# A change to a kernel

A Trainium2 kernel in Tile for eight cores. Each change is traced through the code before it is run; then its result is given, and at the end why.

## The inputs

From the reference program:

~~~python
D_MODEL = 1024
BATCH = 1
SEQ = 512
DEPTH = 2
HEAD_DIM = 64
ROPE_THETA = 10000.0
GRID_W = 64
EPS = 1e-6
NEG_INF = -1e30
A_HEADS = 8
A_KV_HEADS = 2
A_BLOCK = 128
LRU_WIDTH = 512
LRU_BLOCKS = 8
LRU_BLOCK_W = LRU_WIDTH // LRU_BLOCKS
LRU_C = 8.0
CONV_W = 4
CONV_LEFT = 2
C_HEADS = 8
C_KV_HEADS = 2
C_HALF_WINDOW = 128
C_BLOCK = 128
D_PATTERNS = ((128, 1), (512, 4), (2048, 16))
D_GROUPS = 3
D_HEADS = 4
D_BLOCK = 64
N_BRANCH = 4
MLP_HIDDEN = 4 * D_MODEL
IN_SIZES = (
    A_HEADS * HEAD_DIM, A_KV_HEADS * HEAD_DIM, A_KV_HEADS * HEAD_DIM,
    LRU_WIDTH, LRU_WIDTH,
    C_HEADS * HEAD_DIM, C_KV_HEADS * HEAD_DIM, C_KV_HEADS * HEAD_DIM,
    D_GROUPS * D_HEADS * HEAD_DIM, D_GROUPS * D_HEADS * HEAD_DIM, D_GROUPS * D_HEADS * HEAD_DIM,
    N_BRANCH * D_MODEL,
)
N_IN = sum(IN_SIZES)
kernel_name = "hybrid_parallel_gated_encoder"
_drawn_inputs = setup_float32
def setup_float32(seed: int = 0) -> dict:
    key = jax.random.key(0)
    ks = jax.random.split(key, 20)
    f32 = jnp.float32
    def nrm(k, shape, scale):
        return jax.random.normal(k, shape, f32) * scale
    a0 = jax.random.uniform(ks[9], (DEPTH, 2, LRU_WIDTH), f32, 0.9, 0.999)
    p = a0 ** (1.0 / LRU_C)
    lru_lambda = jnp.log(p) - jnp.log1p(-p)
    return {
        "x": nrm(ks[0], (BATCH, SEQ, D_MODEL), 1.0),
        "norm_mix_g": 1.0 + nrm(ks[1], (DEPTH, D_MODEL), 0.02),
        "w_in": nrm(ks[2], (DEPTH, D_MODEL, N_IN), D_MODEL ** -0.5),
        "gate_bias": nrm(ks[3], (DEPTH, N_BRANCH, D_MODEL), 0.02),
        "qk_norm_g": 1.0 + nrm(ks[4], (DEPTH, 2, HEAD_DIM), 0.02),
        "conv_w": nrm(ks[5], (DEPTH, CONV_W, LRU_WIDTH), CONV_W ** -0.5),
        "conv_b": nrm(ks[6], (DEPTH, LRU_WIDTH), 0.02),
        "lru_gate_w": nrm(ks[7], (DEPTH, 2, 2, LRU_BLOCKS, LRU_BLOCK_W, LRU_BLOCK_W), LRU_BLOCK_W ** -0.5),
        "lru_gate_b": nrm(ks[8], (DEPTH, 2, 2, LRU_WIDTH), 0.02),
        "lru_lambda": lru_lambda,
        "sink_logit": nrm(ks[10], (DEPTH, C_HEADS), 1.0),
        "w_proj_a": nrm(ks[11], (DEPTH, A_HEADS * HEAD_DIM, D_MODEL), (A_HEADS * HEAD_DIM) ** -0.5),
        "w_proj_b": nrm(ks[12], (DEPTH, LRU_WIDTH, D_MODEL), LRU_WIDTH ** -0.5),
        "w_proj_c": nrm(ks[13], (DEPTH, C_HEADS * HEAD_DIM, D_MODEL), (C_HEADS * HEAD_DIM) ** -0.5),
        "w_proj_d": nrm(ks[14], (DEPTH, D_HEADS * HEAD_DIM, D_MODEL), (D_HEADS * HEAD_DIM) ** -0.5),
        "w_out": nrm(ks[15], (DEPTH, D_MODEL, D_MODEL), D_MODEL ** -0.5),
        "norm_mlp_g": 1.0 + nrm(ks[16], (DEPTH, D_MODEL), 0.02),
        "w_mlp1": nrm(ks[17], (DEPTH, D_MODEL, MLP_HIDDEN), D_MODEL ** -0.5),
        "w_mlp2": nrm(ks[18], (DEPTH, MLP_HIDDEN, D_MODEL), MLP_HIDDEN ** -0.5),
        "norm_final_g": 1.0 + nrm(ks[19], (D_MODEL,), 0.02),
    }
def setup_float32(seed=0):
    import zlib
    import numpy as np
    out = dict(_drawn_inputs(seed))
    spreads = {}
    factors = {'gate_bias': 8.0,
     'qk_norm_g': 8.0,
     'lru_gate_b': 8.0,
     'sink_logit': 8.0,
     'norm_final_g': 2.871}
    for name, (base, spread) in spreads.items():
        noise = np.random.default_rng([zlib.crc32(name.encode()), seed]).standard_normal(out[name].shape)
        drawn = base * np.exp(spread * noise) if base else spread * noise
        out[name] = __import__('jax').numpy.asarray(drawn.astype(out[name].dtype))
    for name, factor in factors.items():
        out[name] = (out[name] * factor).astype(out[name].dtype)
    return out
def setup_inputs():
    return {k: jnp.asarray(v).astype(jnp.bfloat16) for k, v in setup_float32(0).items()}
~~~

## The kernel

This version passes the check below. Parts that the changes do not touch are left out, as marked.

~~~python
import numpy as np
import ml_dtypes
import concourse.bass as bass
from concourse import mybir
BF = mybir.dt.bfloat16
F32 = mybir.dt.float32
ALU = mybir.AluOpType
AF = mybir.ActivationFunctionType
AX = mybir.AxisListType
GROUPS = [list(range(8))]
CORES = ("core_a", "core_b", "hbm")
NEG = -1e30
# ... lines 13 to 33 left out
def _rope(pos, dim):
    inv = 10000.0 ** (-np.arange(0, dim, 2, dtype=np.float64) / dim)
    ang = pos.astype(np.float64)[:, None] * inv[None, :]
    return np.cos(ang).T, np.sin(ang).T
def _tables():
    t = np.arange(512)
    rc, rs = _rope(t // 64, 32)
    cc, cs = _rope(t % 64, 32)
    sc, ss = _rope(t, 64)
    a_c = np.concatenate([rc, rc, cc, cc], 0)
    a_s = np.concatenate([rs, rs, cs, cs], 0)
    s_c = np.concatenate([sc, sc], 0)
    s_s = np.concatenate([ss, ss], 0)
    def qk(c, s):
        return np.stack([np.concatenate([c * 0.125, c], 0), np.concatenate([s * 0.125, s], 0)], 1)
# ... lines 49 to 55 stand in the diff
        tt = np.concatenate([4 * i + q, 4 * i + 2 + q])
        pc, ps = s_c[:, tt], s_s[:, tt]
        c2, s2 = np.concatenate([pc, pc], 0), np.concatenate([ps, ps], 0)
        par.append(np.stack([c2 * 0.125, s2 * 0.125, c2, s2], 1))
    out["tab_d"] = np.stack(par, 0)
    def rot(kind):
        m = np.zeros((64, 64))
# ... lines 63 to 70 left out
    eye2 = np.eye(2)
    i2 = np.zeros((128, 128))
# ... lines 73 to 88 left out
    dd = i[:, None] - i[None, :]
# ... lines 90 to 92 left out
def kernel(tc, ins, outs):
# ... lines 94 to 96 left out
    V, S, G, T = nc.vector, nc.scalar, nc.gpsimd, nc.tensor
    tabs = {}
    for k, v in _tables().items():
        dt = np.float32 if k == "tab_a" else ml_dtypes.bfloat16
        tabs[k] = nc.inline_tensor(np.ascontiguousarray(v.astype(dt)), name=k)
    cpool = tc.tile_pool(name="const", bufs=1)
    wpool = tc.tile_pool(name="weights", bufs=1)
    apool = tc.tile_pool(name="acts", bufs=1)
# ... lines 105 to 108 left out
    with cpool as cp, wpool as wp, apool as ap, pmm as pm, pbig as pb, order:
        def ct(shape, dt, name):
            return cp.tile(list(shape), dt, name=name)
        def mm(shape=(128, 512), dt=F32, name="mm"):
            return pm.tile(list(shape), dt, name=name, tag="mm")
        def big():
            return pb.tile([128, 2, 512], F32, name="sbig", tag="sbig")
        def at(shape, dt, name, tag=None, bufs=None):
            return ap.tile(list(shape), dt, name=name, tag=tag or name, **({"bufs": bufs} if bufs else {}))
        def dep(later, first):
            tc.add_manual_dep(later.ins, first.ins.name, mybir.DependencyInfo(
# ... lines 120 to 124 left out
        mats = ct([128, 6, 128], BF, "mats")
        S.dma_start(out=mats[:], in_=tabs["mats"][:, :, :])
        gmix = ct([128, 2, 512], BF, "gmix")
        for h in range(2):
            nc.sync.dma_start(out=gmix[64 * h:64 * h + 64, :, :],
                              in_=ins["norm_mix_g"][:, 512 * h:512 * h + 512].unsqueeze(0).broadcast_to([64, 2, 512]))
        ident, _, blk, i2, _, r_s = (mats[:, j, :] for j in range(6))
        W = []
        w_in = ins["w_in"]
        for l in range(2):
            W.append({
                "in": wp.tile([128, 8, 1600], BF, name=f"win{l}"),
                "ab": wp.tile([128, 8, 128], BF, name=f"wab{l}"),
                "cd": wp.tile([128, 8, 128], BF, name=f"wcd{l}"),
            })
        hd, kv, dh, gd = pid * 64, (pid // 4) * 64, (pid // 2) * 64, pid * 128
        GATE = [(1088 + 128 * b, 128, 4864 + 1024 * b, gd) for b in range(4)]
        WIN = [
# ... lines 143 to 151 stand in the diff
        pend = []
        def queue_in(l, a=0, b=None):
            wv = w_in[l].rearrange("(k p) c -> p k c", p=128)
            for dst, n, base, step in WIN[a:b]:
                pend.append((W[l]["in"][:, :, dst:dst + n], wv[:, :, bass.ds(step + base, n)]))
        def queue_proj(l):
            for key, lo, nm in (("ab", 0, "w_proj_a"), ("ab", 64, "w_proj_b"), ("cd", 0, "w_proj_c")):
                pend.append((W[l][key][lo:lo + 64, :, :], ins[nm][l].rearrange("(r p) c -> p r c", p=64)))
            pend.append((W[l]["cd"][64:128, 0:4, :], ins["w_proj_d"][l].rearrange("(r p) c -> p r c", p=64)))
        def queue_rest(l):
# ... lines 162 to 164 left out
            for t, nm, step in ((wo, "w_out", 2), (w1, "w_mlp1", 4), (w2, "w_mlp2", 2)):
                src = ins[nm][l].rearrange("(k p) c -> p k c", p=128)
                for k in range(0, t.shape[1], step):
                    pend.append((t[:, k:k + step, :], src[:, k:k + step, :]))
            W[l].update(wo=wo, w1=w1, w2=w2)
        def load(n, after=None):
            for j in range(min(n, len(pend))):
                dst, src = pend.pop(0)
                d = nc.sync.dma_start(out=dst, in_=src)
                if after is not None and j == 0:
                    dep(d, after)
        ident32 = ct([128, 128], F32, "ident32")
        V.tensor_copy(ident32[:], mats[:, 0, :])
        pair = ct([128, 128], F32, "pair")
        V.tensor_copy(pair[:], mats[:, 1, :])
        vraw = ct([NVEC, 128], BF, "vraw")
        V.memset(vraw[:], 0.0)
        vec = ct([128, NVEC], F32, "vec")
        def vload(key, off, n, src, lo=0, hi=128):
            r0 = VEC[key] + off
            pend.append((vraw[r0:r0 + n, lo:hi], src))
        def vecs(key, n):
            return vec[:, VEC[key]:VEC[key] + n]
# ... lines 188 to 193 stand in the diff
            for d in range(2):
                vload("lgb", 2 * l, 2, ins["lru_gate_b"][l, d], 64 * d, 64 * d + 64)
        vload("lam", 0, 2, ins["lru_lambda"].rearrange("l d c -> l (d c)"))
# ... lines 197 to 207 stand in the diff
        msk0 = ct([128, 2, 512], BF, "msk0")
        msk12 = ct([128, 4, 128], BF, "msk12")
        sinkr = ct([128, 2], BF, "sinkr")
        pend.append((tab_c[:], tabs["tab_c"][:, :, :]))
        for l in range(2):
            for d in range(2):
                pend.append((gw[:, l, :, d, :], ins["lru_gate_w"][l, d, :, 0].rearrange("g c e -> c g e")))
        pend.append((tab_a[:], tabs["tab_a"][:, :, :]))
# ... lines 216 to 222 stand in the diff
        pend.append((msk0[:], tabs["mask_0"][bass.ds(par, 1)].rearrange("o p b t -> p (o b) t")))
        pend.append((msk12[:], tabs["mask_12"][:, :, :]))
        queue_in(0, 18)
        phase1 = len(pend)
        queue_proj(0)
        queue_rest(0)
        queue_in(1)
        queue_proj(1)
        def col(val, name):
            t = ct([128, 1], F32, name)
            V.memset(t[:], val)
            return t
# ... lines 235 to 241 stand in the diff
        sink = ct([128, 2], F32, "sink")
        lgbh = ct([128, 4], F32, "lgbh")
# ... lines 244 to 250 stand in the diff
            T.transpose(pv[:], vraw[:], mats[0:NVEC, 0, 0:NVEC])
            V.tensor_copy(vec[:], pv[:])
            V.tensor_copy(ra[:], mats[:, 4, :])
            V.tensor_scalar(lgbh[:], vecs("lgb", 4), 0.5, None, op0=ALU.mult)
            V.tensor_scalar(gbh[:], vecs("gbias", 8), 0.5, None, op0=ALU.mult)
            lam = vecs("lam", 2)
            spa = at([128, 2], F32, "spa")
            spb = at([128, 2], F32, "spb")
            S.activation(spa[:], lam, AF.Abs)
            S.activation(spa[:], spa[:], AF.Exp, scale=-1.0)
            S.activation(spa[:], spa[:], AF.Ln, bias=1.0)
            V.tensor_scalar(spb[:], lam, -1.0, 0.0, op0=ALU.mult, op1=ALU.max)
            V.tensor_tensor(spa[:], spa[:], spb[:], op=ALU.add)
# ... lines 264 to 272 stand in the diff
                incs = []
                for j, (dst, src, kw) in enumerate(parts):
                    incs.append(cc.remote_dma_broadcast_einops(dst, src, remote_sem=cc.sems[j], **kw))
                for j, (dst, src, kw) in enumerate(parts):
                    cc.wait_inc(cc.sems[j], incs[j], acquire=[dst])
        def warm(n):
            ps = mm(name="warm")
            for _ in range(n):
                T.matmul(ps[:], ident, gmix[:, 0, :], start=True, stop=True)
        REP = dict(repeat="R p f -> S p R f")
        REPK = dict(repeat="R p k t -> S p k R t")
        HALF = (slice(0, 256), slice(256, 512))
        KO = [(c, i, 4 * (i // 2) + 2 * c + i % 2) for c in range(2) for i in range(4)]
        def sumsq(x, parts):
            ssq = at([128, 2], F32, "ssq")
            for c, sl in enumerate(parts):
                junk = at([128, 512], BF, "junk", tag="sq")
                S.activation(junk[:, sl], x[:, sl], AF.Square, accum_out=ssq[:, c:c + 1])
            ps = mm((128, 1), F32, "ps_ssq")
# ... lines 292 to 294 left out
        def rstd_of(x, parts=HALF):
            ps = sumsq(x, parts)
# ... lines 297 to 304 left out
        def mix_gather(l, x):
# ... lines 306 to 311 left out
            pt = mm((128, 4, 128), F32, "pt")
# ... lines 313 to 316 left out
            hn = [at([128, 4, 8, 64], BF, f"hn{c}") for c in range(2)]
# ... lines 318 to 320 left out
            mark = V.tensor_copy(v4(hi[0][:]), hq(pt, 0))
# ... lines 322 to 332 left out
        def mlp_gather(l):
            pt = mm((128, 4, 128), F32, "pt")
# ... lines 335 to 337 left out
            hn = [at([128, 4, 8, 64], BF, f"hn{c}") for c in range(2)]
# ... lines 339 to 344 left out
            ps = sumsq(xres, HALF)
# ... lines 346 to 351 left out
        L, R = slice(0, 64), slice(64, 128)
        def layer(l, x):
            win, wab, wcd = W[l]["in"], W[l]["ab"], W[l]["cd"]
            hn, hl, mark = mix_gather(l, x)
# ... lines 356 to 359 left out
            def pace(n, ins_):
                load(n, ins_)
            def proj(c0, n, name, src=None):
                ps = mm((n, 512), F32, name)
                for c, i, k in KO:
                    T.matmul(ps[:], win[:, k, c0:c0 + n], hn[c][:, i, :], start=(c == 0 and i == 0), stop=(c == 1 and i == 3))
                return ps
            def proj_par(c0, n, name):
                ps = mm((n, 256), F32, name)
                for c, i, k in KO:
                    mv = hn[c][:, i, :].rearrange("p (i b q) -> p q b i", b=2, q=2)[:, bass.ds(ppar, 1)].rearrange("p q b i -> p (q b) i")
                    T.matmul(ps[:], win[:, k, c0:c0 + n], mv, start=(c == 0 and i == 0), stop=(c == 1 and i == 3))
                return ps
            def accum(ps, c0, src, cs, first, last, n=128):
                for c in cs:
                    for i in range(4):
                        k = 4 * (i // 2) + 2 * c + i % 2
                        T.matmul(ps[:], win[:, k, c0:c0 + n], src[c][:, i, :], start=(first and c == 0 and i == 0), stop=(last and c == 1 and i == 3))
            bxy, qkc = mm(name="bxy"), mm(name="qkc")
            accum(bxy, 256, hn, (0,), True, False)
# ... lines 380 to 386 stand in the diff
            gy = y2
            G.tensor_tensor(y2[R], yv[R], yv[R], op=ALU.mult)
            G.tensor_scalar(y2[R], y2[R], 0.044715, 1.0, op0=ALU.mult, op1=ALU.add)
            G.tensor_tensor(y2[R], y2[R], yv[R], op=ALU.mult)
            def rope(ps, cs, sn, outs_):
                n, f = ps.shape[0], ps.shape[1]
                t = at([n, f], BF, "re", bufs=2)
                S.activation(t[:], ps[:], AF.Copy)
                a1 = at([n, f], BF, "rope1", bufs=2)
                G.tensor_tensor(a1[:], t[:], cs, op=ALU.mult)
                def turn():
                    pr = mm((n, f), F32, "rot")
                    T.matmul(pr[:], r_s[0:n, 0:n], t[:], start=True, stop=True)
                    def fin():
                        a2_ = at([n, f], BF, "rope2")
                        V.tensor_tensor(a2_[:], pr[:], sn, op=ALU.mult)
                        res = []
                        for nm, sl in outs_:
                            o = at([sl.stop - sl.start, f], BF, nm)
                            V.tensor_tensor(o[:], a1[sl, :], a2_[sl, :], op=ALU.add)
                            res.append(o)
                        return res
# ... lines 409 to 423 stand in the diff
                T.matmul(psg[:], gw[:, l, g].rearrange("p d e -> p (d e)"), xc[0:64, :], start=True, stop=True)
# ... lines 425 to 467 stand in the diff
                d = at([128, n, 128], BF, name)
# ... lines 469 to 506 stand in the diff
            S.activation(ka[R], t1[R], AF.Copy)
            S.activation(qa[L], t1[L], AF.Copy)
# ... lines 509 to 523 stand in the diff
            nma = at([128, 4], F32, "nma")
            pa = at([128, 4, 512], BF, "pa")
            la = at([128, 4], F32, "la")
            sa = []
            for n2 in range(2):
                sp = big()
                sa.append(sp)
                h2_ = slice(2 * n2, 2 * n2 + 2)
                for u_ in range(2):
                    ns = slice(256 * n2 + 128 * u_, 256 * n2 + 128 * u_ + 128)
                    T.matmul(sp[:, u_, :], qa[:, ns], ka[:], start=True, stop=False)
# ... lines 535 to 575 stand in the diff
                    S.activation(pct[:, n, 0:m], pt[:, 0:m], AF.Copy)
            def val_c(n):
                kbs = kbs_of(n)
                for j, kb in enumerate(kbs):
# ... lines 580 to 601 stand in the diff
            for b in range(2):
                bs = slice(128 * b, 128 * b + 128)
                for g in range(2):
                    gs = slice(64 * g, 64 * g + 64)
# ... lines 606 to 627 stand in the diff
                if n % 2:
# ... lines 629 to 647 stand in the diff
                for kb in range(4):
# ... lines 649 to 662 stand in the diff
                    T.matmul(pod[R, b, :], v12[:, b, 64 * g:64 * g + 64], pd1[:, b, g, :], start=(g == 0), stop=False)
                for kb in range(4):
                    T.matmul(pod[R, b, I0[kb]:I0[kb] + 64], vs[:, kb, 2, :], pd0[:, kb, b, :], start=False, stop=(kb == 3))
            yd = at([128, 256], BF, "yd", tag="vt")
            V.tensor_copy(yd[R, :], pod[R].rearrange("p b i -> p (b i)"))
            psh = mm(name="hsum")
# ... lines 669 to 680 stand in the diff
                (ycd[L], yc[:], REP),
                (yab[L], ya[:], REP),
                (ycd[R, :, 0:256], yd[R, :], REP),
                (yab[R], yb[R, :], REP),
            ])
            mt = at([128, 4, 512], BF, "mt", tag="pa")
            def merge(pairs):
                ps = {b: mm(name="pj") for b in pairs}
                for r in range(8):
                    for b in pairs:
                        wt, yt = (wab, yab) if b < 2 else (wcd, ycd)
                        s = (L, R, L, R)[b]
                        if b < 3:
                            T.matmul(ps[b][:], wt[s, r, :], yt[s, r, :], start=(r == 0), stop=(r == 7))
                        elif r < 4:
                            mv = yt[s, 2 * r:2 * r + 2, 0:256].rearrange("p q (b i) -> p i b q", b=2)
                            T.matmul(ps[b][:], wt[s, r, :], mv, start=(r == 0), stop=(r == 3))
                for b in pairs:
                    V.scalar_tensor_tensor(mt[:, b, :], gt[:, b, :], 1.0, ps[b][:], op0=ALU.add, op1=ALU.mult)
# ... lines 700 to 709 stand in the diff
            a2a = dict(rearrange="R p S f -> S p R f")
            exchange([mr[:]], [(mr[:], mg[:].rearrange("p (s f) -> p s f", s=8), a2a)])
            pso = mm(name="pso")
            wo = W[l]["wo"]
            for r in range(8):
                for hh in range(2):
                    T.matmul(pso[64 * hh:64 * hh + 64, :], mr[:, r, :], wo[:, r, 512 * hh:512 * hh + 512], start=(r == 0), stop=(r == 7))
            V.scalar_tensor_tensor(xres[:], pso[:], 0.5, xres[:], op0=ALU.mult, op1=ALU.add)
            if l == 1:
                load(100)
                gfin16 = at([128, 512], BF, "gfin16", tag="kl")
                W[1]["gfin"] = gfin16
                for h in range(2):
                    nc.sync.dma_start(out=gfin16[64 * h:64 * h + 64, :],
                                      in_=ins["norm_final_g"][512 * h:512 * h + 512].unsqueeze(0).broadcast_to([64, 512]))
            h2, r2 = mlp_gather(l)
            w1, w2 = W[l]["w1"], W[l]["w2"]
            hid = at([128, 4, 512], BF, "hid", tag="pat")
            pm1 = [mm(name="m1") for _ in range(4)]
            for c in range(2):
                for j in range(4):
                    for i in range(4):
# ... lines 732 to 740 stand in the diff
            for c in range(2):
                ms, mrv = msb[:, c], mrb[:, c]
                for s2 in range(4):
                    ps = mm((128, 2, 256), F32, "m2")
                    for u_ in range(2):
                        t0 = 64 * (2 * s2 + u_)
                        for j in range(4):
                            for hh in range(2):
                                o = 512 * hh + 256 * c
                                T.matmul(ps[64 * hh:64 * hh + 64, u_, :], hid[:, j, t0:t0 + 64], w2[:, j, o:o + 256], start=(j == 0), stop=(j == 3))
                    if s2 % 2:
                        mark = V.tensor_copy(ms[:, 2 * s2:2 * s2 + 2, :], ps[:])
                    else:
                        mark = S.activation(ms[:, 2 * s2:2 * s2 + 2, :], ps[:], AF.Copy)
                    pace(1, mark)
                parts.append((mrv, ms, a2a))
# ... lines 757 to 767 left out
        fin = at([128, 512], BF, "fin", tag="mg")
# ... lines 769 to 775 left out
~~~

## The check

Each version is built for the chip and then run in the instruction-level simulator with its race detector on. The run must end, and the outputs must be finite and agree with the reference within bounds. A version can fail by a data race, a semaphore race, a deadlock, NaN or inf, wrong values, a read of memory that it has not written, or a refusal by the build. The simulator fills memory that was never written with NaN and refuses most reads of bytes that still belong to an earlier tile. Tile gives a tile its slot at its first write; tiles of one tag take their slots in the order in which the code first writes them, while other ready work may be reordered; a deadlock over slots is found when the kernel is built.

## Change 1, to the kernel above

~~~diff
--- before.py
+++ after.py
@@ -49,7 +49,9 @@
     out = {}
     out["tab_a"] = qk(a_c, a_s)
     out["tab_c"] = qk(s_c, s_s)
-    out["tab_k0"] = np.stack([s_c, s_s], 1)
+    kc_ = np.concatenate([sc, sc], 0).T.reshape(4, 128, 64)
+    ks_ = np.concatenate([-ss, ss], 0).T.reshape(4, 128, 64)
+    out["tab_k0"] = np.stack([kc_, ks_], 0).transpose(2, 0, 1, 3)
     i = np.arange(128)
     par = []
     for q in range(2):
@@ -143,9 +145,9 @@
             (256, 64, 768, hd), (320, 64, 1280, hd),
             (128, 64, 1792, hd), (192, 64, 2304, kv),
             (0, 64, 0, hd), (64, 64, 512, kv), GATE[0],
-            (640, 64, 3328, dh),
+            (576, 64, 3328, dh),
             (384, 64, 640, kv), (448, 64, 2432, kv), (512, 64, 4096, dh),
-            (576, 64, 2560, dh), (704, 64, 2816, dh), (768, 64, 3072, dh),
+            (640, 64, 2560, dh), (704, 64, 2816, dh), (768, 64, 3072, dh),
             (832, 64, 3584, dh), (896, 64, 3840, dh),
             (960, 64, 4352, dh), (1024, 64, 4608, dh), GATE[1], GATE[2], GATE[3],
         ]
@@ -188,6 +190,7 @@
         queue_in(0, 0, 2)
         vload("qkg", 0, 2, ins["qk_norm_g"].rearrange("l j d -> l (j d)"))
         vload("convw", 0, 8, ins["conv_w"].rearrange("l j c -> (l j) c"), 0, 64)
+        vload("convw", 0, 8, ins["conv_w"].rearrange("l j c -> (l j) c"), 64, 128)
         vload("convb", 0, 2, ins["conv_b"][:, :], 0, 64)
         vload("convb", 0, 2, ins["conv_b"][:, :], 64, 128)
         for l in range(2):
@@ -197,11 +200,11 @@
         vload("gbias", 0, 8, ins["gate_bias"].rearrange("l b c -> (l b) c"))
         vload("gnorm", 0, 16, ins["norm_mlp_g"].rearrange("l (k c) -> (l k) c", c=128))
         queue_in(0, 2, 7)
-        load(18)
+        load(19)
         gw = ct([64, 2, 2, 2, 64], BF, "gw")
         tab_a = ct([128, 2, 512], F32, "tab_a")
         tab_c = ct([128, 2, 512], BF, "tab_c")
-        tk0 = ct([64, 2, 512], BF, "tk0")
+        tk0 = ct([128, 2, 4, 64], BF, "tk0")
         par = pid % 2
         td = ct([128, 4, 256], BF, "td")
         mskc = ct([128, 640], BF, "mskc")
@@ -216,7 +219,7 @@
         queue_in(0, 7, 8)
         pend.append((mskc[:], tabs["mask_c"][:, :]))
         queue_in(0, 8, 11)
-        pend.append((tk0[:], tabs["tab_k0"][:, :, :]))
+        pend.append((tk0[:], tabs["tab_k0"][:, :, :, :]))
         pend.append((sinkr[:], ins["sink_logit"].rearrange("l o -> o l").broadcast_to([128, 2])))
         pend.append((td[:], tabs["tab_d"][bass.ds(par, 1)].rearrange("o p a t -> p (o a) t")))
         queue_in(0, 11, 18)
@@ -235,7 +238,7 @@
         tiny = col(1e-30, "tiny")
         lnhalf = col(float(np.log(0.5)), "lnhalf")
         epsc = col(EPS, "epsc")
-        xpad = ct([64, 516], BF, "xpad")
+        xpad = ct([128, 516], BF, "xpad")
         V.memset(xpad[:], 0.0)
         ppar = T.partition_id() % 2
         ra = ct([128, 128], F32, "ra")
@@ -244,7 +247,7 @@
         gbh = ct([128, 8], F32, "gbh")
         sp4 = ct([128, 2], F32, "sp4")
         sp4n = ct([128, 2], F32, "sp4n")
-        dg = ct([64, 2, 4, 128], BF, "dg")
+        dg = ct([128, 2, 2, 128], BF, "dg")
         convw, convb, qkg = vecs("convw", 8), vecs("convb", 2), vecs("qkg", 2)
         def derive():
             pv = mm((128, NVEC), BF, "pv")
@@ -264,9 +267,11 @@
             V.tensor_scalar(sp4[:], spa[:], 4.0, None, op0=ALU.mult)
             V.tensor_scalar(sp4n[:], spa[:], -4.0, None, op0=ALU.mult)
             for l in range(2):
-                for j in range(4):
-                    w = convw[0:64, 4 * l + j:4 * l + j + 1]
-                    V.tensor_scalar(dg[:, l, j, 0:64], mats[0:64, 0, 0:64], w, None, op0=ALU.mult)
+                for j in range(2):
+                    for s_ in range(2):
+                        p_ = slice(64 * s_, 64 * s_ + 64)
+                        w = convw[p_, 4 * l + j + 2 * s_:4 * l + j + 2 * s_ + 1]
+                        V.tensor_scalar(dg[p_, l, j, 0:64], mats[p_, 0, p_], w, None, op0=ALU.mult)
                     V.tensor_copy(dg[:, l, j, 64:128], dg[:, l, j, 0:64])
         def exchange(dst_all, parts):
             with tc.collective(replica_groups=GROUPS, shared_outs=dst_all, sems=len(parts)) as cc:
@@ -380,7 +385,8 @@
             accum(qkc, 128, hn, (0,), True, False)
             accum(bxy, 256, hn, (1,), False, True)
             accum(qkc, 128, hn, (1,), False, True)
-            S.activation(xpad[:, 2:514], bxy[0:64, :], AF.Copy)
+            S.activation(xpad[L, 2:514], bxy[L, :], AF.Copy)
+            V.tensor_copy(xpad[R, 0:512], bxy[L, :])
             yv = at([128, 512], BF, "yv")
             S.activation(yv[R, :], bxy[R, :], AF.Copy)
             y2 = at([128, 512], BF, "y2")
@@ -409,15 +415,14 @@
                     return fin
                 return turn
             psc = mm(name="conv")
-            for t in range(4):
-                T.matmul(psc[:], dg[:, l, t, :], xpad[:, t:t + 512], start=(t == 0), stop=(t == 3))
+            for t in range(2):
+                T.matmul(psc[:], dg[:, l, t, :], xpad[:, t:t + 512], start=(t == 0), stop=(t == 1))
             turn = rope(qkc, tab_c[:, 0, :], tab_c[:, 1, :], [("qc", L), ("kc", R)])
             xc = at([128, 512], BF, "xc")
             S.activation(xc[:], psc[:], AF.Identity, bias=convb[:, l:l + 1])
-            fin = turn()
             psa = mm(name="qka")
             accum(psa, 0, hn, (0, 1), True, False)
-            qc, kc = fin()
+            qc, kc = turn()()
             th = []
             for g in range(2):
                 psg = mm(name="lg")
@@ -425,43 +430,49 @@
                 tg = at([128, 512], F32, f"tg{g}")
                 S.activation(tg[:], psg[:], AF.Tanh, scale=0.5, bias=lgbh[:, 2 * l + g:2 * l + g + 1])
                 th.append(tg)
+            a = at([128, 512], F32, "lru_a")
+            S.activation(a[:], th[0][:], AF.Exp, scale=sp4n[:, l:l + 1], bias=sp4n[:, l:l + 1])
+            a2 = at([128, 512], F32, "lru_a2")
+            G.tensor_tensor(a2[:], a[:], a[:], op=ALU.mult)
+            ty = at([128, 512], F32, "lru_t", tag="tg0")
+            S.activation(ty[:], th[0][:], AF.Tanh, scale=sp4[:, l:l + 1], bias=sp4[:, l:l + 1])
             accum(psa, 0, hl, (0, 1), False, True)
+            V.scalar_tensor_tensor(a2[:], a2[:], 1.0, ty[:], op0=ALU.add, op1=ALU.mult)
             sq = at([128, 512], BF, "sq")
             S.activation(sq[:], psa[:], AF.Square)
             qs = at([128, 512], F32, "qs")
             S.activation(qs[:], psa[:], AF.Copy, scale=qkg[:, l:l + 1])
-            a = at([128, 512], F32, "lru_a")
-            S.activation(a[:], th[0][:], AF.Exp, scale=sp4n[:, l:l + 1], bias=sp4n[:, l:l + 1])
-            ty = at([128, 512], F32, "lru_t")
-            mark = S.activation(ty[:], th[0][:], AF.Tanh, scale=sp4[:, l:l + 1], bias=sp4[:, l:l + 1])
-            pace(0, mark)
             S.activation(y2[R], y2[R], AF.Tanh, scale=0.7978845608028654)
-            g0 = mm(name="gps")
-            accum(g0, 1088, hn, (0, 1), True, True)
+            t1 = at([128, 512], F32, "t1")
+            G.tensor_tensor(t1[:], qs[:], tab_a[:, 0, :], op=ALU.mult)
+            vs = at([128, 4, 3, 64], BF, "vs")
+            kt = at([128, 4, 64], BF, "kt")
+            vps = []
+            def values(n2):
+                ps = mm((128, 2, 256), F32, "vps")
+                for u_ in range(2):
+                    n = 2 * n2 + u_
+                    for c, i, k in KO:
+                        T.matmul(ps[:, u_, :], hn[c][:, i, 128 * n:128 * n + 128], win[:, k, 384:640], start=(c == 0 and i == 0), stop=(c == 1 and i == 3))
+                vps.append(ps)
+            def values_out(n2):
+                n_ = slice(2 * n2, 2 * n2 + 2)
+                S.activation(vs[:, n_].rearrange("p n b e -> p n (b e)"), vps[n2][:, :, 0:192], AF.Copy)
+                return S.activation(kt[:, n_], vps[n2][:, :, 192:256], AF.Copy)
+            values(0)
             pss = mm(name="pss")
             T.matmul(pss[:], blk, sq[:], start=True, stop=True)
             prt = mm(name="rota")
             T.matmul(prt[:], ra[:], qs[:], start=True, stop=True)
-            gt = at([128, 4, 512], BF, "gt")
-            def gate_act(b, ps):
-                return S.activation(gt[:, b, :], ps, AF.Tanh, scale=0.5, bias=gbh[:, 4 * l + b:4 * l + b + 1])
-            pace(3, gate_act(0, g0[:]))
-            t1 = at([128, 512], F32, "t1")
-            G.tensor_tensor(t1[:], qs[:], tab_a[:, 0, :], op=ALU.mult)
+            S.activation(a2[:], a2[:], AF.Ln, bias=tiny[:])
+            rs = at([128, 512], F32, "rs")
+            S.activation(rs[:], pss[:], AF.Ln, scale=1.0 / 64, bias=epsc[:])
+            pace(1, S.activation(rs[:], rs[:], AF.Exp, scale=-0.5))
             V.scalar_tensor_tensor(gy[R], y2[R], 1.0, yv[R], op0=ALU.add, op1=ALU.mult)
             V.tensor_tensor(qs[:], prt[:], tab_a[:, 1, :], op=ALU.mult)
             V.tensor_tensor(t1[:], t1[:], qs[:], op=ALU.add)
-            a2 = at([128, 512], F32, "lru_a2", tag="tg0")
-            G.tensor_tensor(a2[:], a[:], a[:], op=ALU.mult)
-            rs = at([128, 512], F32, "rs")
-            S.activation(rs[:], pss[:], AF.Ln, scale=1.0 / 64, bias=epsc[:])
-            S.activation(rs[:], rs[:], AF.Exp, scale=-0.5)
             if l == 0:
                 V.tensor_copy(sink[:], sinkr[:])
-            def negmax(mx, n, name):
-                t = at([128, n], F32, name)
-                V.tensor_scalar(t[:], mx[:], -1.0, None, op0=ALU.mult)
-                return t
             def recip_diag(ls, n, name):
                 ri = at([128, n], F32, name + "r")
                 V.reciprocal(ri[:], ls[:])
@@ -469,38 +480,37 @@
                 for j in range(n):
                     V.tensor_scalar(d[:, j, :], ident, ri[:, j:j + 1], None, op0=ALU.mult)
                 return d
+            def kbs_of(n):
+                return [kb for kb in (n - 1, n, n + 1) if 0 <= kb < 4]
             mcx = at([128, 4], F32, "mcx")
+            nmc = at([128, 4], F32, "nmc")
             pc = at([128, 4, 384], BF, "pc")
             lc = at([128, 4], F32, "lc")
             sc = []
             for n2 in range(2):
-                base = 128 * n2
                 sp = big()
                 sc.append(sp)
                 for u_ in range(2):
                     n = 2 * n2 + u_
-                    mo = (256, 128, 128, 0)[n]
-                    T.matmul(sp[:, u_, 0:384], ident, mskc[:, mo:mo + 384], start=True, stop=False)
-                    T.matmul(sp[:, u_, 0:384], qc[:, 128 * n:128 * n + 128], kc[:, base:base + 384], start=False, stop=True)
-                V.tensor_reduce(mcx[:, 2 * n2:2 * n2 + 2], sp[:, :, 0:384], axis=AX.X, op=ALU.max)
-            V.tensor_scalar(mcx[:], mcx[:], sink[:, l:l + 1], None, op0=ALU.max)
-            nmc = negmax(mcx, 4, "nmc")
+                    kbs = kbs_of(n)
+                    w_ = 128 * len(kbs)
+                    T.matmul(sp[:, u_, 0:w_], qc[:, 128 * n:128 * n + 128], kc[:, 128 * kbs[0]:128 * kbs[0] + w_], start=True, stop=False)
+                    edge = [kb for kb in kbs if kb != n]
+                    for kb in edge:
+                        mo = 128 * (kb - n) + 256
+                        o = 128 * (kb - kbs[0])
+                        T.matmul(sp[:, u_, o:o + 128], ident, mskc[:, mo:mo + 128], start=False, stop=(kb == edge[-1]))
+                    V.tensor_reduce(mcx[:, n:n + 1], sp[:, u_, 0:w_], axis=AX.X, op=ALU.max)
+            values(1)
+            V.tensor_scalar(nmc[:], mcx[:], sink[:, l:l + 1], -1.0, op0=ALU.max, op1=ALU.mult)
             V.tensor_tensor(t1[:], t1[:], rs[:], op=ALU.mult)
-            k0p = proj(640, 64, "k0ps")
-            vs = at([128, 4, 3, 64], BF, "vs")
-            def values(n2):
-                ps = mm((128, 2, 192), F32, "vps")
-                for u_ in range(2):
-                    n = 2 * n2 + u_
-                    for c, i, k in KO:
-                        T.matmul(ps[:, u_, :], hn[c][:, i, 128 * n:128 * n + 128], win[:, k, 384:576], start=(c == 0 and i == 0), stop=(c == 1 and i == 3))
-                return S.activation(vs[:, 2 * n2:2 * n2 + 2].rearrange("p n b e -> p n (b e)"), ps[:], AF.Copy)
+            values_out(0)
             es = at([128, 4], F32, "es")
             S.activation(es[:], nmc[:], AF.Exp, bias=sink[:, l:l + 1])
             def exp_c(n):
-                return S.activation(pc[:, n, :], sc[n // 2][:, n % 2, 0:384], AF.Exp, bias=nmc[:, n:n + 1], accum_out=lc[:, n:n + 1])
+                w_ = 128 * len(kbs_of(n))
+                return S.activation(pc[:, n, 0:w_], sc[n // 2][:, n % 2, 0:w_], AF.Exp, bias=nmc[:, n:n + 1], accum_out=lc[:, n:n + 1])
             exp_c(0)
-            mark = exp_c(1)
             qa = at([128, 512], BF, "qa")
             ka = at([128, 512], BF, "ka")
             kl = at([64, 512], BF, "kl")
@@ -509,15 +519,22 @@
             G.tensor_copy(ka[L], ka[R])
             V.tensor_tensor(kl[:], t1[R], ka[R], op=ALU.subtract)
             V.tensor_tensor(qa[R], t1[L], qa[L], op=ALU.subtract)
-            pace(2, mark)
+            pace(2, exp_c(1))
             exp_c(2)
-            exp_c(3)
-            turn = rope(k0p, tk0[:, 0, :], tk0[:, 1, :], [("k0", L)])
-            pace(3, values(0))
-            fin = turn()
-            pace(2, values(1))
-            (k0,) = fin()
-            V.scalar_tensor_tensor(a2[:], a2[:], 1.0, ty[:], op0=ALU.add, op1=ALU.mult)
+            pace(1, exp_c(3))
+            q0p = proj_par(640, 64, "q0ps")
+            q12p = proj_par(704, 128, "q12ps")
+            pace(2, values_out(1))
+            ka1 = at([128, 4, 64], BF, "ka1", tag="rope1", bufs=2)
+            G.tensor_tensor(ka1[:], kt[:], tk0[:, 0], op=ALU.mult)
+            ka2 = at([128, 4, 64], BF, "ka2", tag="rope2")
+            V.tensor_tensor(ka2[:].rearrange("p n (h e) -> p n h e", h=2), kt[:].rearrange("p n (h e) -> p n h e", h=2)[:, :, ::-1, :],
+                            tk0[:, 1].rearrange("p n (h e) -> p n h e", h=2), op=ALU.mult)
+            V.tensor_tensor(kt[:], ka1[:], ka2[:], op=ALU.add)
+            sr = at([128, 512], BF, "sr")
+            S.activation(sr[:], a2[:], AF.Exp, scale=0.5, bias=lnhalf[:])
+            xs = at([128, 512], BF, "xs")
+            G.tensor_tensor(xs[:], xc[:], sr[:], op=ALU.mult)
             V.tensor_tensor(lc[:], lc[:], es[:], op=ALU.add)
             dc = recip_diag(lc, 4, "dc")
             ma = at([128, 4], F32, "ma")
@@ -535,41 +552,42 @@
                     T.matmul(sp[:, u_, :], qa[L, ns], kl[:], start=False, stop=True)
                 V.tensor_reduce(ma[:, h2_], sp[:], axis=AX.X, op=ALU.max)
                 V.tensor_scalar(nma[:, h2_], ma[:, h2_], -1.0, None, op0=ALU.mult)
-            turn = rope(proj_par(576, 64, "q0ps"), td[L, 0, :], td[L, 1, :], [("q0", L)])
+            turn = rope(q0p, td[L, 0, :], td[L, 1, :], [("q0", L)])
             B_ = slice(0, 128)
-            q12p = proj_par(704, 128, "q12ps")
-            (q0,) = turn()()
-            S.activation(a2[:], a2[:], AF.Ln, bias=tiny[:])
-            sr = at([128, 512], BF, "sr", tag="lru_t")
-            S.activation(sr[:], a2[:], AF.Exp, scale=0.5, bias=lnhalf[:])
-            xs = at([128, 512], BF, "xs")
-            G.tensor_tensor(xs[:], xc[:], sr[:], op=ALU.mult)
-            turn = rope(q12p, td[:, 0, :], td[:, 1, :], [("q12", B_)])
+            turn2 = rope(q12p, td[:, 0, :], td[:, 1, :], [("q12", B_)])
+            fin = turn()
+            fin2 = turn2()
+            (q0,) = fin()
+            (q12,) = fin2()
             k12p = proj_par(832, 128, "k12ps")
-            (q12,) = turn()()
+            vtp = proj_par(960, 128, "vtps")
             def exp_a(n):
                 return S.activation(pa[:, n, :], sa[n // 2][:, n % 2, :], AF.Exp, bias=nma[:, n:n + 1], accum_out=la[:, n:n + 1])
             exp_a(0)
-            mark = exp_a(1)
-            pace(3, mark)
+            pace(2, exp_a(1))
             turn = rope(k12p, td[:, 2, :], td[:, 3, :], [("k12", B_)])
-            vtp = proj_par(960, 128, "vtps")
-            (k12,) = turn()()
+            exp_a(2)
+            pace(2, exp_a(3))
             vt = at([128, 256], BF, "vt")
             S.activation(vt[:], vtp[:], AF.Copy)
-            exp_a(2)
-            pace(3, exp_a(3))
+            u = th[1]
+            V.scalar_tensor_tensor(u[:], th[1][:], 1.0, xs[:], op0=ALU.add, op1=ALU.mult)
+            pkt = mm((64, 4, 128), BF, "pkt")
+            for n in range(4):
+                T.transpose(pkt[:, n, :], kt[:, n, :], ident)
+            k0 = at([64, 512], BF, "k0")
+            V.tensor_copy(k0[:], pkt[:].rearrange("p n t -> p (n t)"))
+            fin = turn()
+            (k12,) = fin()
+            da = recip_diag(la, 4, "da")
+            h = at([128, 512], BF, "lru_h", tag="xs")
             pct = at([128, 4, 3, 128], BF, "pct")
             poc = mm((64, 512), F32, "poc")
-            def kbs_of(n):
-                return [kb for kb in (n - 1, n, n + 1) if 0 <= kb < 4]
             def turn_c(n):
-                base = 0 if n < 2 else 1
                 m = len(kbs_of(n))
                 pt = mm((128, 3, 128), F32, "ptp")
-                for j, kb in enumerate(kbs_of(n)):
-                    o = 128 * (kb - base)
-                    T.matmul(pt[:, j, :], pc[:, n, o:o + 128], dc[:, n, :], start=True, stop=True)
+                for j in range(m):
+                    T.matmul(pt[:, j, :], pc[:, n, 128 * j:128 * j + 128], dc[:, n, :], start=True, stop=True)
                 if n % 2:
                     V.tensor_copy(pct[:, n, 0:m], pt[:, 0:m])
                 else:
@@ -580,22 +598,14 @@
                     T.matmul(poc[:, 128 * n:128 * n + 128], vs[:, kb, 1, :], pct[:, n, j, :], start=(j == 0), stop=(j == len(kbs) - 1))
             turn_c(0)
             turn_c(1)
-            v12 = at([128, 2, 128], BF, "v12")
-            ps = mm((128, 2, 128), BF, "v12ps")
-            for b in range(2):
-                T.transpose(ps[:, b, :], vt[:, 128 * b:128 * b + 128], ident)
-            V.tensor_copy(v12[:], ps[:])
             md = at([128, 2], F32, "md")
             md2 = at([128, 2], F32, "md2")
+            nmd = at([128, 2], F32, "nmd")
             s0 = big()
             for b in range(2):
                 T.matmul(s0[:, b, :], ident, msk0[:, b, :], start=True, stop=False)
                 T.matmul(s0[:, b, :], q0[:, 128 * b:128 * b + 128], k0[:], start=False, stop=True)
             V.tensor_reduce(md[:], s0[:], axis=AX.X, op=ALU.max)
-            val_c(0)
-            turn_c(2)
-            val_c(1)
-            turn_c(3)
             s1 = big()
             for g in range(2):
                 T.matmul(s1[:, g, 0:256], ident, msk12[:, 2 * g:2 * g + 2, :], start=True, stop=False)
@@ -606,22 +616,16 @@
                     T.matmul(s1[:, g, bs], q12[gs, bs], k12[gs, bs], start=False, stop=(b == 1))
             V.tensor_reduce(md2[:], s1[:, :, 0:256].rearrange("p g (b i) -> p b g i", b=2), axis=AX.XY, op=ALU.max)
             V.tensor_tensor(md[:], md[:], md2[:], op=ALU.max)
-            nmd = negmax(md, 2, "nmd")
-            da = recip_diag(la, 4, "da")
-            val_c(2)
-            val_c(3)
+            V.tensor_scalar(nmd[:], md[:], -1.0, None, op0=ALU.mult)
+            turn_c(2)
+            val_c(0)
+            val_c(1)
             ld = at([128, 2], F32, "ld")
             ld2 = at([128, 2], F32, "ld2")
-            p0 = at([128, 2, 512], BF, "p0", tag="pc")
+            p0 = at([128, 2, 512], BF, "p0", tag="tg0")
             p12 = at([128, 2, 2, 128], BF, "p12")
-            for b in range(2):
-                S.activation(p0[:, b, :], s0[:, b, :], AF.Exp, bias=nmd[:, b:b + 1], accum_out=ld[:, b:b + 1])
-                mark = S.activation(p12[:, b], s1[:, :, 128 * b:128 * b + 128], AF.Exp, bias=nmd[:, b:b + 1], accum_out=ld2[:, b:b + 1])
-            pace(2, mark)
-            yc = at([64, 512], BF, "yc")
-            V.tensor_copy(yc[:], poc[:])
             pat = at([128, 4, 4, 128], BF, "pat")
-            for n in range(4):
+            def turn_a(n):
                 pt = mm((128, 4, 128), F32, "ptp")
                 for kb in range(4):
                     T.matmul(pt[:, kb, :], pa[:, n, 128 * kb:128 * kb + 128], da[:, n, :], start=True, stop=True)
@@ -629,19 +633,37 @@
                     V.tensor_copy(pat[:, n], pt[:])
                 else:
                     S.activation(pat[:, n], pt[:], AF.Copy)
-            u = th[1]
-            V.scalar_tensor_tensor(u[:], th[1][:], 1.0, xs[:], op0=ALU.add, op1=ALU.mult)
-            V.tensor_tensor(ld[:], ld[:], ld2[:], op=ALU.add)
-            dd = recip_diag(ld, 2, "dd")
-            h = at([128, 512], BF, "lru_h", tag="xs")
-            V.tensor_tensor_scan(h[0:64, :], a[0:64, :], u[0:64, :], 0.0, op0=ALU.mult, op1=ALU.add)
-            gA = big()
-            def gate_mm(b, ps):
-                for c, i, k in KO:
-                    T.matmul(ps, win[:, k, 1088 + 128 * b:1216 + 128 * b], hn[c][:, i, :], start=(c == 0 and i == 0), stop=(c == 1 and i == 3))
+            def exp_d(b):
+                S.activation(p0[:, b, :], s0[:, b, :], AF.Exp, bias=nmd[:, b:b + 1], accum_out=ld[:, b:b + 1])
+                return S.activation(p12[:, b], s1[:, :, 128 * b:128 * b + 128], AF.Exp, bias=nmd[:, b:b + 1], accum_out=ld2[:, b:b + 1])
+            turn_a(0)
+            turn_c(3)
+            turn_a(1)
+            exp_d(0)
+            val_c(2)
+            val_c(3)
+            turn_a(2)
+            turn_a(3)
+            exp_d(1)
+            yc = at([64, 512], BF, "yc")
+            S.activation(yc[:], poc[:], AF.Copy)
+            v12 = at([128, 2, 128], BF, "v12")
+            ps = mm((128, 2, 128), BF, "v12ps")
+            for b in range(2):
+                T.transpose(ps[:, b, :], vt[:, 128 * b:128 * b + 128], ident)
+            V.tensor_copy(v12[:], ps[:])
             poa = mm((64, 512), F32, "poa")
             for kb in range(4):
                 T.matmul(poa[:], vs[:, kb, 0, :], pat[:, :, kb, :], start=(kb == 0), stop=(kb == 3))
+            V.tensor_tensor(ld[:], ld[:], ld2[:], op=ALU.add)
+            dd = recip_diag(ld, 2, "dd")
+            V.tensor_tensor_scan(h[0:64, :], a[0:64, :], u[0:64, :], 0.0, op0=ALU.mult, op1=ALU.add)
+            gt = at([128, 4, 512], BF, "gt")
+            def gate(b):
+                ps = proj(1088 + 128 * b, 128, "gps")
+                return S.activation(gt[:, b, :], ps[:], AF.Tanh, scale=0.5, bias=gbh[:, 4 * l + b:4 * l + b + 1])
+            ya = at([64, 512], BF, "ya")
+            S.activation(ya[:], poa[:], AF.Copy)
             pt0 = mm((128, 4, 2, 64), F32, "ptp")
             pt1 = mm((128, 2, 2, 128), F32, "ptp")
             for b in range(2):
@@ -649,14 +671,12 @@
                     T.matmul(pt0[:, kb, b, :], p0[:, b, 128 * kb:128 * kb + 128], dd[:, b, I0[kb]:I0[kb] + 64], start=True, stop=True)
                 for g in range(2):
                     T.matmul(pt1[:, b, g, :], p12[:, b, g, :], dd[:, b, :], start=True, stop=True)
-            ya = at([64, 512], BF, "ya")
-            S.activation(ya[:], poa[:], AF.Copy)
             pd0 = at([128, 4, 2, 64], BF, "pd0")
             S.activation(pd0[:], pt0[:], AF.Copy)
             pd1 = at([128, 2, 2, 128], BF, "pd1")
             V.tensor_copy(pd1[:], pt1[:])
             V.tensor_tensor_scan(h[64:128, ::-1], a[64:128, ::-1], u[64:128, ::-1], 0.0, op0=ALU.mult, op1=ALU.add)
-            gate_mm(1, gA[:, 0, :])
+            pace(2, gate(0))
             pod = mm((128, 2, 128), F32, "pod")
             for b in range(2):
                 for g in range(2):
@@ -669,12 +689,8 @@
             T.matmul(psh[R, :], i2[:, R], h[:], start=True, stop=True)
             yb = at([128, 512], BF, "yb")
             V.scalar_tensor_tensor(yb[R, :], psh[R, :], 0.5, gy[R, :], op0=ALU.mult, op1=ALU.mult)
-            gate_mm(2, gA[:, 1, :])
-            gB = mm(name="gps")
-            gate_mm(3, gB[:])
-            pace(2, gate_act(1, gA[:, 0, :]))
-            pace(2, gate_act(2, gA[:, 1, :]))
-            pace(2, gate_act(3, gB[:]))
+            for b in range(1, 4):
+                pace(2, gate(b))
             yab = at([128, 8, 512], BF, "yab", tag="b1")
             ycd = at([128, 8, 512], BF, "ycd", tag="b2")
             exchange([yab[:], ycd[:]], [
@@ -700,10 +716,9 @@
             m01 = at([128, 512], F32, "m01", tag="rs")
             merge((2, 3))
             G.tensor_tensor(m01[:], mt[:, 2, :], mt[:, 3, :], op=ALU.add)
-            merge((0,))
+            merge((0, 1))
             V.tensor_tensor(m01[:], m01[:], mt[:, 0, :], op=ALU.add)
-            merge((1,))
-            warm(10)
+            warm(8)
             mg = at([128, 512], BF, "mg")
             V.tensor_tensor(mg[:], m01[:], mt[:, 1, :], op=ALU.add)
             mr = at([128, 8, 64], BF, "mr")
@@ -732,9 +747,11 @@
                         k = 4 * (i // 2) + 2 * c + i % 2
                         T.matmul(pm1[j][:], w1[:, k, 128 * j:128 * j + 128], h2[c][:, i, :], start=(c == 0 and i == 0), stop=(c == 1 and i == 3))
             for j in range(4):
-                rl = at([128, 512], F32, "relu", tag=("tg0", "tg1")[j % 2])
-                S.activation(rl[:], pm1[j][:], AF.Relu)
-                pace(2, V.tensor_tensor(hid[:, j, :], rl[:], rl[:], op=ALU.mult))
+                rl = at([128, 512], F32, "relu", tag=("lru_a2", "tg1")[j % 2])
+                for sl in HALF if j == 3 else (slice(0, 512),):
+                    S.activation(rl[:, sl], pm1[j][:, sl], AF.Relu)
+                    mark = V.tensor_tensor(hid[:, j, sl], rl[:, sl], rl[:, sl], op=ALU.mult)
+                pace(2, mark)
             parts = []
             msb = at([128, 2, 8, 256], BF, "msb", tag="b1")
             mrb = at([128, 2, 8, 256], BF, "mrb", tag="b2")
~~~

### Trace

1. The hunks in order, with no judgement yet.
 - `tab_k0`/`tk0`: the table becomes token-major, [128,2,4,64].
 - `WIN`: columns 576 and 640 swap the k0 and q0 weights.
 - `vload`/`load`: a second `convw` load is added and `load(18)` becomes 19.
 - `xpad`, `dg`: both grow to 128 partitions, with `dg` holding 2 taps. The conv runs two matmuls.
 - `xc`/`psa`: `turn` moves after `psa`.
 - LRU: `a`, `a2`, `ty` move up. `ty` takes tag `tg0`; `a2` takes its own tag.
 - `values` computes 256 columns and `kt` is new.
 - Branch c: scores use only valid blocks, and the mask matmuls come after the score matmul.
 - Branch d: k0 is rotated in token layout and transposed into `pkt`. `q0p`/`q12p` move up. `p0` takes tag `tg0`.
 - Gates: each uses an `mm` tile; `gA` is gone. `sr` loses tag `lru_t`.
 - `merge((0, 1))`, `warm(8)`; relu tags become `lru_a2`/`tg1`, with the last hidden block in halves.

2. Table. `np.concatenate([sc, sc], 0).T` is [512,64], reshaped to [4,128,64]. The stack is [2,4,128,64], and `transpose(2, 0, 1, 3)` gives [128,2,4,64], matching `tk0`. The k0 rotation multiplies the half-swapped `kt` by `[-ss, ss]`, so element 0 becomes x0·c − x32·s and element 32 becomes x32·c + x0·s, a half rotation. The sign inside `r_s` stands in left-out lines.

3. Weights. `values` reads `win[:, k, 384:640]`: 384 is a-values, 448 c-values, 512 d-values, 576 now base 3328. `vs` takes 0:192 and `kt` takes 192:256. `proj_par(640, 64, "q0ps")` reads base 2560. The names follow the swap.

4. Conv. Does the upper half of `xpad` hold the right shift? `xpad[L, 2:514]` and `xpad[R, 0:512]` both hold bxy, so R at index i equals L at i+2. With t=0 the halves give taps 0 and 2; with t=1, taps 1 and 3. The last trip reads `xpad[R, 1:513]`; index 512 is never overwritten after `V.memset(xpad[:], 0.0)`, which is what L index 514 would hold. `dg` for s_=1 uses `convw[p_, 4*l + j + 2]` at partitions 64 to 127, filled by the added load, and `load(19)` covers one more entry. ScalarE and VectorE both read `bxy`; as the Trainium skill's page "PSUM — Partial Sum Buffer" states, two engines on the same bank and quadrant collide even as readers, and Tile's bank tracking orders the pair.

5. LRU block, tag by tag. `at` is `ap.tile(list(shape), dt, name=name, tag=tag or name, **({"bufs": bufs} if bufs else {}))` on `apool = tc.tile_pool(name="acts", bufs=1)`. `tg = at([128, 512], F32, f"tg{g}")` for g=0 is therefore tag `tg0` with one slot, and `th[0]` is that tile. The new lines are:
 `ty = at([128, 512], F32, "lru_t", tag="tg0")`
 `S.activation(ty[:], th[0][:], AF.Tanh, ...)`.
 Can `ty` receive a slot? Its first write is this activation. The only slot of `tg0` belongs to `th[0]`, last written by the Tanh of `psg` and read by the `a` Exp and by this same activation. A tile is released after all its accessors, and this activation is an accessor of `th[0]`. So the activation needs the slot before it can run, and the slot is freed only after it has run. The cycle has length one and no schedule breaks it.

6. Could an extra buffer or a different tile close this? No `bufs` is given for either `tg0` tile, and no other line printed between them rebinds `th[0]`. Before the change the second `tg0` tile was `a2 = at([128, 512], F32, "lru_a2", tag="tg0")`, first written by `G.tensor_tensor(a2[:], a[:], a[:], ...)`, which reads only `a`; `lru_t` had its own tag. There the last reader of `th[0]` was an earlier, separate instruction. An elementwise in-place update would name the same tile on both sides, as `S.activation(rs[:], rs[:], ...)` does; here they are two tiles. The wait on oneself stands, in layer 0 already.

7. Other shared tags. `p0` on `tg0` follows `ty`, whose last reader is `V.scalar_tensor_tensor(a2[:], a2[:], 1.0, ty[:], ...)`, well before. `ka1` is on `rope1` with bufs=2: the order is qkc, ka1, q0, q12, k12; q0 and q12 are live together and fill exactly two slots. `ka2` on single `rope2` is read by the `kt` add before `fin()` writes the next. `h` on `xs` follows the `u` operation that reads `xs`. The relu tiles on `lru_a2` follow the `sr` read.

8. PSUM. `vps` is 2·256·4 = 2048 bytes, one bank, and the second column group opens after the first has closed. Score widths are 256, 384, 384 and 256. For n=1 the blocks are 0, 1, 2: the score group opens on all 384 columns, and the masks for kb 0 and kb 2 add at offsets 0 and 256 with `mo` 128 and 384; the last carries `stop`. `exp_c` and `turn_c` use the same compact offsets. For big tiles, `s0` and `s1` follow `sa`, whose exponentials come earlier. Each `ptp` is copied out at once while `poc` stays open. The `mm` buffer count is in left-out lines.

9. Remaining operands: `pkt` is bf16 from bf16 `kt`, 1024 bytes, copied to `k0` before the `s0` matmul. Gpsimd reads only SBUF (`kt`, `tk0`, `a`). `merge((0, 1))` holds two `mm` tiles, as `merge((2, 3))` does.

10. Weighing: the layout, conv and mask rewrites trace through. The one fault met is `ty` asking for the single `tg0` slot in the instruction that still reads `th[0]` from it. It holds on every schedule and would be met while the kernel is being built, ahead of any numeric effect. The forecast is a deadlock over slots.

Verdict before the run: it deadlocks (chance of passing: 4 in 100).

### Result

The version deadlocked.

~~~text
concourse.bass_interp.DeadlockException: Deadlock detected!
Tile lru_t_370 (needed by I-371, InstActivation from kernel.py::438) is waiting for a slot of tag 'tg0' of pool 'acts' (bufs=1); all of that tag's slots are held by tg0_360.
If the tiles on a line above must be live at the same time, raise bufs= for their tag or give some of them another tag.
Core 0, ins I-380, InstTensorScalarPtr from kernel.py::440 deadlocked waiting for instruction I-371, InstActivation from kernel.py::438 to complete in instruction I-380
Core 0, ins I-382, InstActivation from kernel.py::442 deadlocked waiting for instruction I-371, InstActivation from kernel.py::438 to start in instruction I-382
Core 0, ins I-384, InstActivation from kernel.py::444 deadlocked waiting for instruction I-382, InstActivation from kernel.py::442 to start in instruction I-384
Core 0, ins I-385, InstActivation from kernel.py::445 deadlocked waiting for instruction I-384, InstActivation from kernel.py::444 to start in instruction I-385
Core 0, ins I-387, InstTensorTensor from kernel.py::447 deadlocked waiting for instruction I-384, InstActivation from kernel.py::444 to complete in instruction I-387
Core 0, ins I-408, InstMatmult from kernel.py::464 deadlocked waiting for instruction I-382, InstActivation from kernel.py::442 to complete in instruction I-408
Core 0, ins I-410, InstMatmult from kernel.py::466 deadlocked waiting for instruction I-384, InstActivation from kernel.py::444 to complete in instruction I-410
Core 0, ins I-410, InstMatmult from kernel.py::466 deadlocked waiting for instruction I-408, InstMatmult from kernel.py::464 to start in instruction I-410
Core 0, ins I-411, InstActivation from kernel.py::467 deadlocked waiting for instruction I-380, InstTensorScalarPtr from kernel.py::440 to complete in instruction I-411
Core 0, ins I-411, InstActivation from kernel.py::467 deadlocked waiting for instructi
~~~

## Trying a fix

Step 5 found this fault: lru_t_370, needed by I-371, waits for the single slot of `tg0`, held by tg0_360, which is `th[0]`. The Tanh must update that tile in place. A separate tag would also cure it, but would take more SBUF.

~~~diff
--- before.py
+++ after.py
@@ -435,5 +435,5 @@
             a2 = at([128, 512], F32, "lru_a2")
             G.tensor_tensor(a2[:], a[:], a[:], op=ALU.mult)
-            ty = at([128, 512], F32, "lru_t", tag="tg0")
+            ty = th[0]
             S.activation(ty[:], th[0][:], AF.Tanh, scale=sp4[:, l:l + 1], bias=sp4[:, l:l + 1])
             accum(psa, 0, hl, (0, 1), False, True)
~~~

With `ty` naming `th[0]`, the Tanh asks for no second slot and overwrites its input element by element. The `a` Exp reads the old value before it, and `p0` takes `tg0` only after the update of `a2` has read `ty`. No space is added. The remaining risk is a fault that the deadlock hid, in the left-out count of `mm` buffers, the SBUF total or the reversed half view for `ka2`; the printed lines favour a pass. Chance of passing: 85 in 100.

The patched version passed the check.

The run confirms that the in-place Tanh removes the cycle and that no second fault lay behind it in the check; the patched version was not run on a chip. The patch cures the fault. The Tanh overwrites `th[0]` after the `a` Exp has read it, an order that the tag reuse also intended, so it gives up no part of the change. The other hunks passed together and none was tested alone.

## Why change 1 failed

An instruction that first writes a tile cannot take a slot whose holder it also reads, because Tile frees a slot only after every accessor of its tile. Here `bufs=1` gives the shared tag `tg0` a single slot, so no other slot was there to take. Before the change the tag's second tile was written from `a[:]` alone, so `th[0]` could be released first.

On a chip. The build stops while the instructions are being ordered, so no program exists and nothing reaches a chip.

The trace in hindsight. The forecast was right, and by the right cause. Step 5 decided it, and step 6 correctly excludes a `bufs` argument and names what the former `a2` line did differently. The score widths and mask offsets of step 8 and the conv taps of step 4 hold when recounted. Step 3's `WIN` column map and step 2's rotation agree with the code, step 2 leaving the sign in `r_s` to left-out lines. The `mm` buffer count in step 8 is likewise left out. The patched version keeps the conv, mask and k0 rewrites, which settles those doubts for the check.

To carry over. When a change moves a tile onto a shared tag, check that one of the tag's slots can be released before the new tile's first write. If every slot is held by a tile that this very instruction, or one that must come after it, still reads, the slot never comes free and the build deadlocks.
